# A change to a kernel

A Trainium2 kernel in Tile for eight cores. Each change is traced through the code before it is run; then its result is given, and at the end why.

## The inputs

From the reference program:

~~~python
D_MODEL = 1024
BATCH = 1
SEQ = 2048
DEPTH = 1
CHUNK = 64
D_MIX = D_MODEL
D_LRU = D_MIX // 2
D_ATTN = D_MIX - D_LRU
HEAD_DIM = 64
N_ATTN_HEADS = D_ATTN // HEAD_DIM
LRU_BLOCKS = 8
LRU_BLOCK_W = D_LRU // LRU_BLOCKS
CONV_W = 4
LRU_C = 8.0
Q_BLOCK = 128
N_IN = 2 * D_LRU + 4 * D_ATTN + N_ATTN_HEADS
DEEPNORM_ALPHA = (2.0 * DEPTH) ** 0.25
DEEPNORM_BETA = (8.0 * DEPTH) ** -0.25
LN_EPS = 1e-5
NEG_INF = -1e30
kernel_name = "hymba_rglru_fox_adaln_deepnorm"
_first_inputs = setup_float32
_narrow_inputs = setup_float32
~~~

The reference program's inputs, by name, type and shape, before any split over the cores:

~~~text
x: bfloat16 [1, 2048, 1024]
c: bfloat16 [1, 1024]
w_ada: bfloat16 [1, 1024, 3072]
b_ada: bfloat16 [1, 3072]
w_in: bfloat16 [1, 1024, 3080]
b_fgate: bfloat16 [1, 8]
conv_w: bfloat16 [1, 4, 512]
conv_b: bfloat16 [1, 512]
w_gate_a: bfloat16 [1, 8, 64, 64]
b_gate_a: bfloat16 [1, 512]
w_gate_x: bfloat16 [1, 8, 64, 64]
b_gate_x: bfloat16 [1, 512]
lru_lambda: bfloat16 [1, 512]
norm_lru: bfloat16 [1, 512]
norm_attn: bfloat16 [1, 512]
w_out: bfloat16 [1, 1024, 1024]
ln_gain: bfloat16 [1, 1024]
ln_bias: bfloat16 [1, 1024]
~~~

## The kernel

This version passes the check below.

~~~python
import math
from concourse import mybir, bass
from concourse.libnrt import PhysicalAddress, get_dma_mask_from_physical, logical_to_physical_core_id
AF = mybir.ActivationFunctionType
OP = mybir.AluOpType
AX = mybir.AxisListType
ET = mybir.EngineType
ALL = ("core_a", "core_b", "hbm")
NEG = -1e30
ALPHA = 2.0 ** 0.25
EPS = 1e-5
def input_shard_spec():
    return {
        "x": (None, ALL, None),
        "w_ada": (None, None, ALL),
        "b_ada": (None, ALL),
        "conv_w": (None, None, ALL),
        "conv_b": (None, ALL),
        "w_gate_a": (None, ALL, None, None),
        "b_gate_a": (None, ALL),
        "w_gate_x": (None, ALL, None, None),
        "b_gate_x": (None, ALL),
        "lru_lambda": (None, ALL),
        "norm_lru": (None, ALL),
        "norm_attn": (None, ALL),
    }
def kernel(tc, ins, outs):
    nc = tc.nc
    bf = mybir.dt.bfloat16
    f32 = mybir.dt.float32
    out = outs[0]
    G = [list(range(8))]
    V, S, P, T = nc.vector, nc.scalar, nc.gpsimd, nc.tensor
    with (
        tc.sbuf_pool(name="big", bufs=1) as big,
        tc.sbuf_pool(name="work", bufs=2) as work,
        tc.psum_pool(name="ps", bufs=2) as ps,
    ):
        every = [big.tile([128, 8, 8, 64], bf, name=f"every{j}") for j in range(4)]
        modall = big.tile([128, 8, 3], f32, name="modall")
        lfc = big.tile([128, 8, 2], f32, name="lfc")
        rml = big.tile([128, 8, 66], f32, name="rml")
        rma = [big.tile([64, 8, 128], bf, name=f"rma{t}") for t in range(2)]
        rsa = [big.tile([128, 8, 1], f32, name=f"rsa{t}") for t in range(2)]
        gath = [big.tile([128, 8, 1024], bf, name=f"gath{t}") for t in range(2)]
        def build(cc):
            s_ev, s_mod, s_lf, s_l, s_a, s_s, s_g = (
                cc.sems[0:4], cc.sems[4], cc.sems[5], cc.sems[6], cc.sems[7:9], cc.sems[9:11], cc.sems[11:19])
            def bcast(dst, src, sem, **kw):
                inc = cc.remote_dma_broadcast_einops(dst, src, remote_sem=sem, **kw)
                cc.wait_inc(sem, inc, acquire=[dst])
            S.preload_act_table_set("silu_and_others")
            cst = big.tile([8, 128], bf, name="cst")
            nc.sync.dma_start(out=cst[:], in_=ins["c"][0].rearrange("(k p) -> k p", k=8))
            xt = [big.tile([128, 1024], bf, name=f"xt{t}") for t in range(2)]
            nc.sync.dma_start(out=xt[0][:], in_=ins["x"][0, 0:128, :])
            wada = work.tile([128, 8, 384], bf, name="wada", tag="E", bufs=1)
            nc.sync.dma_start(out=wada[:], in_=ins["w_ada"][0].rearrange("(k p) n -> p k n", k=8))
            badas = big.tile([1, 384], bf, name="badas")
            nc.sync.dma_start(out=badas[:], in_=ins["b_ada"][:, :])
            nc.sync.dma_start(out=xt[1][:], in_=ins["x"][0, 128:256, :])
            pid = nc.sync.partition_id()
            wr = [big.tile([128, 8, 2, 64], bf, name=f"wr{m}") for m in range(3)]
            def load_w(m):
                for g in range(2):
                    src = ins["w_in"][0, :, bass.ds(pid * 64 + 512 * (2 * m + g), 64)]
                    nc.sync.dma_start(out=wr[m][:, :, g, :], in_=src.rearrange("(k p) f -> p k f", k=8))
            load_w(1)
            load_w(0)
            ident = big.tile([128, 128], bf, name="ident")
            P.memset(ident[:], 0.0)
            P.affine_select(out=ident[:], in_=ident[:], compare_op=OP.not_equal, fill=1.0, base=0,
                            pattern=[[-1, 128]], channel_multiplier=1)
            mhalf = big.tile([128, 8], f32, name="mhalf")
            P.memset(mhalf[:], -0.5)
            warm = big.tile([128, 512], bf, name="warm")
            V.memset(warm[:], 0.5)
            onesb = big.tile([128, 128], bf, name="onesb")
            V.memset(onesb[:], 1.0)
            onesf = big.tile([128, 128], f32, name="onesf")
            V.memset(onesf[:], 1.0)
            tiny = big.tile([128, 1], f32, name="tiny")
            V.memset(tiny[:], 1e-37)
            lnh = big.tile([128, 1], f32, name="lnh")
            V.memset(lnh[:], math.log(0.5))
            eps = big.tile([128, 1], f32, name="eps")
            V.memset(eps[:], EPS)
            zerob = big.tile([128, 128], bf, name="zerob")
            V.memset(zerob[:], 0.0)
            bones = big.tile([128, 2], bf, name="bones")
            V.memset(bones[:], 0.0)
            V.memset(bones[0:64, 0:1], 1.0)
            V.memset(bones[64:128, 1:2], 1.0)
            mones = big.tile([3, 128], bf, name="mones")
            V.memset(mones[:], -1.0)
            identf = big.tile([128, 128], f32, name="identf")
            P.tensor_copy(identf[:], ident[:])
            wf = big.tile([128, 8, 8], bf, name="wf")
            def keep_warm(n):
                pw = ps.tile([128, 2, 512], f32, name="pw", tag="w")
                for i in range(n):
                    T.matmul(pw[:, i % 2, :], onesb[:], warm[:], start=True, stop=True)
            cact = work.tile([8, 128], bf, name="cact")
            S.activation(cact[:], cst[:], AF.Silu)
            pc = ps.tile([128, 512], f32, name="pc", tag="pv")
            T.transpose(pc[:, 0:4].bitcast(bf), cact[:], ident[0:8, 0:8])
            cT = big.tile([128, 8], bf, name="cT")
            V.tensor_copy(cT[:], pc[:, 0:4].bitcast(bf))
            keep_warm(2)
            rs_, ag_ = [], []
            def ln_stats(t):
                st = work.tile([128, 2, 6], f32, name="st")
                for hh in range(2):
                    V.bn_stats(st[:, hh, :], xt[t][:, 512 * hh:512 * hh + 512])
                ag = work.tile([128, 2], f32, name="ag")
                V.bn_aggr(ag[:], st[:].rearrange("p a b -> p (a b)"))
                ve = work.tile([128, 1], f32, name="ve")
                V.tensor_scalar(ve[:], ag[:, 1:2], EPS, None, OP.add)
                rs = work.tile([128, 1], f32, name="rs")
                P.tensor_tensor(rs[:], ve[:], mhalf[:, 0:1], OP.pow)
                rs_.append(rs)
                ag_.append(ag)
            mine = [big.tile([128, 2, 8, 64], bf, name=f"mine{t}") for t in range(2)]
            def ln_apply(t):
                return ln_flip(ln_norm(t))
            def ln_norm(t):
                xh = work.tile([128, 1024], bf, name="xh", tag="xh", bufs=3)
                V.tensor_scalar(xh[:], xt[t][:], ag_[t][:, 0:1], rs_[t][:], OP.subtract, OP.mult)
                return xh
            def ln_flip(xh):
                pTs = []
                for kh in range(2):
                    pT = ps.tile([128, 2, 512], f32, name="pT", tag="w")[:, 0, :]
                    pTb = pT[:, 0:256].bitcast(bf).rearrange("p (k t) -> p k t", k=4)
                    for k in range(4):
                        kt = 4 * kh + k
                        T.transpose(pTb[:, k, :], xh[:, 128 * kt:128 * kt + 128], ident[:])
                    pTs.append(pTb.rearrange("p k (j t) -> p j k t", j=2))
                return pTs
            def ln_evac(t, pTs):
                V.tensor_copy(mine[t][:, :, 0:4, :], pTs[0])
                S.copy(mine[t][:, :, 4:8, :], pTs[1])
            def gather(t):
                for j in range(2):
                    bcast(every[2 * t + j][:], mine[t][:, j], s_ev[2 * t + j], repeat="R p k t -> S p R k t")
            ln_stats(0)
            pT0 = ln_apply(0)
            pm = ps.tile([128, 512], f32, name="pm", tag="pv")
            for i in range(3):
                for k in range(8):
                    T.matmul(pm[:, i:i + 1], wada[:, k, 128 * i:128 * i + 128], cT[:, k:k + 1],
                             start=(k == 0), stop=False)
                T.matmul(pm[:, i:i + 1], badas[:, 128 * i:128 * i + 128], onesb[0:1, 0:1],
                         start=False, stop=True)
            modc = big.tile([128, 3], f32, name="modc")
            V.tensor_copy(modc[:], pm[:, 0:3])
            keep_warm(8)
            bcast(modall[:], modc[:], s_mod, repeat="R p f -> S p R f")
            mod = modall[:].rearrange("p r i -> p (r i)")
            ln_evac(0, pT0)
            gather(0)
            P.memset(wf[:, 0, 0:1], 0.0)
            P.memset(wr[2][:, 0, 0, 0:1], 0.0)
            nc.sync.dma_start(out=wf[:], in_=ins["w_in"][0, :, 3072:3080].rearrange("(k p) f -> p k f", k=8))
            load_w(2)
            ln_stats(1)
            scl = big.tile([128, 8], f32, name="scl")
            V.tensor_scalar(scl[:], mod[:, 8:16], 1.0, None, OP.add)
            shb = big.tile([128, 8], bf, name="shb")
            V.tensor_copy(shb[:], mod[:, 0:8])
            gtb = big.tile([128, 8], bf, name="gtb")
            V.tensor_copy(gtb[:], mod[:, 16:24])
            wm = [big.tile([128, 8, 128], bf, name=f"wm{m}") for m in range(3)]
            bcol = big.tile([128, 3], f32, name="bcol")
            def modulate(m):
                for k in range(8):
                    V.tensor_scalar(wm[m][:, k, :], wr[m][:, k].rearrange("p g f -> p (g f)"), scl[:, k:k + 1], None,
                                    OP.mult)
            def wbias(m):
                pb = ps.tile([128, 512], f32, name="pb", tag="pv")
                for k in range(8):
                    T.matmul(pb[:, 0:1], wr[m][:, k].rearrange("p g f -> p (g f)"),
                             shb[:, k:k + 1], start=(k == 0), stop=(k == 7))
                V.tensor_copy(bcol[:, m:m + 1], pb[:, 0:1])
            qa = big.tile([128, 2048], bf, name="qa")
            ka = big.tile([128, 2048], bf, name="ka")
            xrB = big.tile([128, 1027], bf, name="xrB")
            sz = big.tile([128, 1024], bf, name="sz")
            vza = big.tile([128, 2048], bf, name="vza")
            def tok(ap, j):
                return ap.rearrange("p (r j t) -> p r j t", j=4, t=64)[:, :, j, :]
            def inproj_steps(j, m, tag=None, hold=None):
                tag = tag or ("s" if m < 2 else "pv")
                if tag == "w":
                    pj = ps.tile([128, 2, 512], f32, name="pjw", tag=tag)[:, 0, :]
                else:
                    pj = ps.tile([128, 512], f32, name="pj", tag=tag)
                for k in range(8):
                    T.matmul(pj[:], wm[m][:, k, :], every[j][:, :, k, :], start=(k == 0), stop=(k == 7))
                    if k % 2 and k < 7:
                        yield
                if hold is None:
                    evac(j, m, pj)
                else:
                    hold.append(lambda: evac(j, m, pj))
            def evac(j, m, pj):
                pv3 = pj[:].rearrange("p (r t) -> p r t", r=8)
                if m == 0:
                    for h in range(2):
                        sl = slice(64 * h, 64 * h + 64)
                        V.tensor_scalar(tok(xrB[sl, 3:1027], j), pv3[0:64, 4 * h:4 * h + 4, :], bcol[0:64, 0:1], None,
                                        OP.add)
                    for h in range(2):
                        sl = slice(64 * h, 64 * h + 64)
                        S.activation(tok(sz[sl, :], j), pv3[64:128, 4 * h:4 * h + 4, :], AF.Silu,
                                     bias=bcol[64:128, 0:1])
                elif m == 1:
                    V.tensor_scalar(tok(qa[0:64, :], j), pv3[0:64], bcol[0:64, 1:2], 0.125, OP.add, OP.mult)
                    V.tensor_scalar(tok(ka[0:64, :], j), pv3[64:128], bcol[64:128, 1:2], None, OP.add)
                else:
                    S.activation(tok(vza[0:64, :], j), pv3[0:64], AF.Identity, bias=bcol[0:64, 2:3])
                    S.activation(tok(vza[64:128, :], j), pv3[64:128], AF.Silu, bias=bcol[64:128, 2:3])
            def inproj(j, m, **kw):
                for _ in inproj_steps(j, m, **kw):
                    pass
            modulate(1)
            wbias(1)
            gateb = big.tile([128, 1024], bf, name="gateb")
            for n in range(2):
                pgt = ps.tile([128, 512], f32, name="pgt", tag="s")
                for k in range(4):
                    T.matmul(pgt[:, 128 * k:128 * k + 128],
                             gtb[:, 4 * n + k:4 * n + k + 1].to_broadcast([128, 128]), ident[:], start=True, stop=True)
                S.copy(gateb[:, 512 * n:512 * n + 512], pgt[:])
            xh1 = ln_norm(1)
            first = inproj_steps(0, 1)
            for _ in range(3):
                next(first)
            pT1 = ln_flip(xh1)
            ln_evac(1, pT1)
            next(first, None)
            gather(1)
            modulate(0)
            wbias(0)
            inproj(1, 1)
            triU = big.tile([128, 128], f32, name="triU")
            P.affine_select(out=triU[:], in_=onesf[:], compare_op=OP.is_ge, fill=0.0, base=0,
                            pattern=[[1, 128]], channel_multiplier=-1)
            maskqk = big.tile([128, 128], bf, name="maskqk")
            P.affine_select(out=maskqk[:], in_=zerob[:], compare_op=OP.is_ge, fill=NEG, base=0,
                            pattern=[[-1, 128]], channel_multiplier=1)
            maskkq = big.tile([128, 128], bf, name="maskkq")
            P.affine_select(out=maskkq[:], in_=zerob[:], compare_op=OP.is_ge, fill=NEG, base=0,
                            pattern=[[1, 128]], channel_multiplier=-1)
            wga = big.tile([128, 128], bf, name="wga")
            wgx = big.tile([128, 128], bf, name="wgx")
            P.memset(wga[:], 0.0)
            P.memset(wgx[:], 0.0)
            P.memset(qa[64:128, :], 0.0)
            P.memset(ka[64:128, :], 1.0)
            P.memset(xrB[0:64, 0:3], 0.0)
            bfg = big.tile([128, 8], bf, name="bfg")
            nc.sync.dma_start(out=bfg[:], in_=ins["b_fgate"][0].partition_broadcast(128))
            prow = big.tile([10, 2, 64], bf, name="prow")
            nc.sync.dma_start(out=prow[0:4, 0, :], in_=ins["conv_w"][0])
            for i, n in enumerate(["conv_b", "b_gate_a", "b_gate_x", "lru_lambda", "norm_lru", "norm_attn"]):
                nc.sync.dma_start(out=prow[4 + i:5 + i, 0, :], in_=ins[n][:, :])
            for h in range(2):
                sl = slice(64 * h, 64 * h + 64)
                nc.sync.dma_start(out=wga[sl, sl], in_=ins["w_gate_a"][0, 0])
                nc.sync.dma_start(out=wgx[sl, sl], in_=ins["w_gate_x"][0, 0])
            nc.sync.dma_start(out=qa[64:67, :], in_=mones[:].unsqueeze(1).to_broadcast([3, 16, 128]))
            P.tensor_copy(prow[:, 1, :], prow[:, 0, :])
            wfm = big.tile([128, 8, 8], bf, name="wfm")
            V.tensor_tensor(wfm[:], wf[:], scl[:].unsqueeze(2).to_broadcast([128, 8, 8]), OP.mult)
            inproj(0, 0)
            lfo = big.tile([128, 8, 2], f32, name="lfo")
            pf = ps.tile([128, 512], f32, name="pf", tag="pv")
            for k in range(8):
                T.matmul(pf[:, 16:24], shb[:, k:k + 1].to_broadcast([128, 128]), wf[:, k, :],
                         start=(k == 0), stop=(k == 7), skip_group_check=True)
            for t in range(2):
                for j in range(2):
                    for k in range(8):
                        T.matmul(pf[64 * j:64 * j + 64, 8 * t:8 * t + 8], mine[t][:, j, k, :], wfm[:, k, :],
                                 start=(k == 0), stop=(k == 7), skip_group_check=True)
            fz = work.tile([128, 2, 8], f32, name="fz")
            bff = work.tile([128, 8], f32, name="bff")
            V.tensor_tensor(bff[:], pf[:, 16:24], bfg[:], OP.add)
            V.tensor_tensor(fz[:], pf[:, 0:16].rearrange("p (t h) -> p t h", t=2),
                            bff[:].unsqueeze(1).to_broadcast([128, 2, 8]), OP.add)
            fab = work.tile([128, 2, 8], f32, name="fab")
            V.scalar_tensor_tensor(fab[:], fz[:], -1.0, fz[:], OP.mult, OP.max)
            S.preload_act_table_set("natural_log_exp_and_others")
            S.activation(fab[:], fab[:], AF.Exp, scale=-1.0)
            S.activation(fab[:], fab[:], AF.Ln, bias=1.0)
            V.scalar_tensor_tensor(lfo[:].rearrange("p h t -> p t h"), fz[:], 0.0, fab[:], OP.min, OP.subtract)
            bcast(lfc[:], lfo[:], s_lf, rearrange="R p S t -> S p R t")
            inproj(2, 1)
            lf2 = lfc[:].rearrange("p r t -> p (r t)")
            cs = work.tile([128, 16], f32, name="cs")
            V.tensor_tensor_scan(cs[:], onesf[:, 0:16], lf2, 0.0, OP.mult, OP.add)
            cx = work.tile([128, 16], f32, name="cx")
            V.tensor_tensor(cx[:], cs[:], lf2, OP.subtract)
            held = []
            inproj(3, 1, tag="w", hold=held)
            pd = ps.tile([128, 512], f32, name="pd", tag="pv")
            T.matmul(pd[:, 0:16], triU[:], lf2, start=True, stop=False)
            T.matmul(pd[:, 0:16], onesf[:], cx[:], start=False, stop=True)
            dd = work.tile([128, 16], f32, name="dd")
            V.tensor_copy(dd[:], pd[:, 0:16])
            d3 = work.tile([128, 3, 16], bf, name="d3")
            V.tensor_copy(d3[:, 0, :], dd[:])
            V.tensor_tensor(dd[:], dd[:], d3[:, 0, :], OP.subtract)
            V.tensor_copy(d3[:, 1, :], dd[:])
            V.tensor_tensor(dd[:], dd[:], d3[:, 1, :], OP.subtract)
            V.tensor_copy(d3[:, 2, :], dd[:])
            pp = ps.tile([128, 512], f32, name="pp", tag="pv")
            T.transpose(pp[:, 0:5].bitcast(bf), prow[:].rearrange("r h c -> r (h c)"), ident[0:10, 0:10])
            pcol = big.tile([128, 10], f32, name="pcol")
            V.tensor_copy(pcol[:], pp[:, 0:5].bitcast(bf))
            cw, cb, lam = pcol[:, 0:4], pcol[:, 4:5], pcol[:, 7:8]
            sp = big.tile([128, 8], f32, name="sp")
            V.scalar_tensor_tensor(sp[:, 0:1], lam, -1.0, lam, OP.mult, OP.max)
            V.tensor_scalar(sp[:, 3:4], lam, -1.0, 0.0, OP.mult, OP.max)
            S.activation(sp[:, 1:2], sp[:, 0:1], AF.Exp, scale=-1.0)
            S.activation(sp[:, 2:3], sp[:, 1:2], AF.Ln, bias=1.0)
            S.preload_act_table_set("silu_and_others")
            part = inproj_steps(1, 0)
            for _ in range(3):
                next(part)
            pdt = ps.tile([128, 512], f32, name="pdt", tag="pv")
            pdb = pdt[0:48, 0:64].bitcast(bf)
            T.transpose(pdb, d3[:].rearrange("p s c -> p (s c)"), ident[:])
            drow = work.tile([48, 128], bf, name="drow")
            V.tensor_copy(drow[:], pdb)
            for s in range(3):
                nc.sync.dma_start(out=ka[64 + s:65 + s, :], in_=drow[16 * s:16 * s + 16, :])
                nc.scalar.dma_start(out=qa[67 + s:68 + s, :], in_=drow[16 * s:16 * s + 16, :])
            held[0]()
            next(part, None)
            wbias(2)
            V.tensor_tensor(sp[:, 4:5], sp[:, 3:4], sp[:, 2:3], OP.add)
            sp4 = big.tile([128, 4], f32, name="sp4")
            V.tensor_scalar(sp4[:, 0:1], sp[:, 4:5], 4.0, None, OP.mult)
            V.tensor_scalar(sp4[:, 1:2], sp[:, 4:5], -4.0, None, OP.mult)
            V.tensor_scalar(sp4[:, 2:3], sp[:, 4:5], -8.0, None, OP.mult)
            hb = big.tile([128, 2], f32, name="hb")
            V.tensor_scalar(hb[:], pcol[:, 5:7], 0.5, None, OP.mult)
            dg = big.tile([128, 4, 128], bf, name="dg")
            for k in range(4):
                V.tensor_scalar(dg[:, k, :], ident[:], cw[:, k:k + 1], None, OP.mult)
            inproj(2, 0)
            modulate(2)
            inproj(3, 0, tag="pv")
            V.tensor_copy(xrB[64:128, 0:3], xrB[0:64, 1024:1027])
            va = big.tile([128, 16, 128], bf, name="va")
            P.memset(va[:, :, 0:64], 1.0)
            xa = [big.tile([128, 1024], f32, name=f"xa{t}") for t in range(2)]
            for t in range(2):
                P.tensor_scalar(xa[t][:], xt[t][:], ALPHA, None, OP.mult)
            wo = big.tile([128, 8, 1024], bf, name="wo")
            wov = ins["w_out"][0].rearrange("(k p) n -> p k n", k=8)
            nc.sync.dma_start(out=wo[:, 0:4], in_=wov[:, 0:4])
            nc.sync.dma_start(out=wo[:, 4:8], in_=wov[:, 4:8])
            gainb = big.tile([128, 1024], bf, name="gainb")
            biasb = big.tile([128, 1024], bf, name="biasb")
            nc.sync.dma_start(out=gainb[:], in_=ins["ln_gain"][0].partition_broadcast(128))
            nc.sync.dma_start(out=biasb[:], in_=ins["ln_bias"][0].partition_broadcast(128))
            msl = big.tile([128, 8, 66], f32, name="msl")
            mslb = msl[:].bitcast(bf)
            msa = [big.tile([128, 8, 128], bf, name=f"msa{t}") for t in range(2)]
            qsa = [big.tile([128, 8, 1], f32, name=f"qsa{t}") for t in range(2)]
            ysq = work.tile([128, 2048], bf, name="ysq", tag="E", bufs=1)
            def sel(ap, t, g, lo):
                return ap.rearrange("p (s t i) -> p s t i", t=2, i=128)[:, 4 * g + lo:4 * g + 4, t, :]
            def rowmax(t, g):
                nm = work.tile([128, 4], bf, name="nm")
                for i in range(4):
                    qt = 8 * g + 2 * i + t
                    nk = 128 * (qt + 1)
                    nch = (nk + 511) // 512
                    nmt = work.tile([128, 4], f32, name="nmt")
                    for ch in range(nch):
                        w = min(512, nk - 512 * ch)
                        sp_ = ps.tile([128, 512], f32, name="s1", tag="s")
                        last = ch == nch - 1
                        T.matmul(sp_[:, 0:w], qa[:, 128 * qt:128 * qt + 128], ka[:, 512 * ch:512 * ch + w],
                                 start=True, stop=not last)
                        if last:
                            T.matmul(sp_[:, w - 128:w], ident[:], maskqk[:], start=False, stop=True)
                        V.tensor_reduce(nmt[:, ch:ch + 1], sp_[:, 0:w], axis=AX.X, op=OP.max, negate=True)
                        if last:
                            V.tensor_reduce(nm[:, i:i + 1], nmt[:, 0:nch], axis=AX.X, op=OP.min)
                        yield
                pmr = ps.tile([128, 512], f32, name="pmr", tag="s")
                for i in range(4):
                    T.matmul(pmr[96:97, 128 * i:128 * i + 128], nm[:, i:i + 1], ident[:], start=True, stop=True)
                S.copy(sel(qa[96:97, :], t, g, 0), pmr[96:97, :].rearrange("p (s i) -> p s i", s=4))
            def key_pairs(t, g):
                kmax = 8 * g + 6 + t
                kt = 0
                while kt <= kmax:
                    lo = max(0, (kt - t - 8 * g + 1) // 2)
                    pair = [kt]
                    if kt + 1 <= kmax and max(0, (kt + 2 - t - 8 * g) // 2) == lo:
                        pair.append(kt + 1)
                    yield t, g, pair, lo, kmax
                    kt += len(pair)
            def scores(t, g, pair, lo, kmax):
                n = 128 * (4 - lo)
                st2 = ps.tile([128, 2, 512], f32, name="st2", tag="w")
                for a, k in enumerate(pair):
                    diag = k >= 8 * g + t and (k - t) % 2 == 0
                    T.matmul(st2[:, a, 0:n], ka[:, 128 * k:128 * k + 128], sel(qa[:], t, g, lo),
                             start=True, stop=not diag)
                    if diag:
                        T.matmul(st2[:, a, 0:128], ident[:], maskkq[:], start=False, stop=True)
                pt = work.tile([128, 2, 512], bf, name="pt", bufs=4)
                S.activation(pt[:, 0:len(pair), 0:n], st2[:, 0:len(pair), 0:n], AF.Exp)
                return pt
            pvas = {}
            later, now = [], [0]
            def catch_up(i):
                while later and later[0][0] <= i:
                    later.pop(0)[1]()
            def values(t, g, pair, lo, kmax, pt):
                n = 128 * (4 - lo)
                if pair[0] == 0:
                    pvas[t, g] = ps.tile([128, 512], f32, name="pva", tag="pv")
                pva = pvas[t, g]
                for a, k in enumerate(pair):
                    T.matmul(pva[:, 512 - n:512], va[:, k, :], pt[:, a, 0:n], start=(k == 0), stop=(k == kmax),
                             skip_group_check=True)
                return pair[-1] == kmax
            def epilogue(t, g):
                pva = pvas[t, g]
                rc = work.tile([128, 512], f32, name="rc", bufs=1)
                S.activation(rc[64:128, :], pva[0:64, :], AF.Ln)
                S.activation(rc[64:128, :], rc[64:128, :], AF.Exp, scale=-1.0)
                later.append((now[0] + (1 if g else 2), lambda: gated(t, g, pva, rc)))
            def gated(t, g, pva, rc):
                final = (t, g) == (1, 1)
                ya = work.tile([128, 512], bf, name="ya")
                V.tensor_tensor(ya[64:128, :], pva[64:128, :], rc[64:128, :], OP.mult)
                yv = ya[64:128, :].rearrange("p (s i) -> p s i", s=4)
                if final:
                    S.activation(sel(ysq[64:128, :], t, g, 0), yv, AF.Square)
                else:
                    V.tensor_tensor(sel(ysq[64:128, :], t, g, 0), yv, yv, OP.mult)
                V.tensor_tensor(msa[t][64:128, 4 * g:4 * g + 4, :], yv, sel(vza[64:128, :], t, g, 0), OP.mult)
            def steps(f, n):
                for _ in range(n):
                    next(f, None)
            def rest(f):
                for _ in f:
                    pass
            def sumsq(dst, lo, ts, tag="s"):
                pss = ps.tile([128, 512], f32, name="pss", tag=tag)
                for c, t in enumerate(ts):
                    for s in range(8):
                        T.matmul(pss[:, 8 * c + s:8 * c + s + 1],
                                 ysq[lo:lo + 64, 256 * s + 128 * t:256 * s + 128 * t + 128],
                                 onesb[lo:lo + 64, 0:1], start=True, stop=True)
                V.tensor_copy(dst, pss[:, 0:8 * len(ts)].rearrange("p (c s) -> p s c", s=8))
            def exchange_lru():
                sumsq(msl[:, :, 64:66], 0, (0, 1))
                bcast(rml[:], msl[:], s_l, rearrange="R p S f -> S p R f")
            def exchange(t):
                bcast(rma[t][:], msa[t][64:128], s_a[t], rearrange="R p S f -> S p R f")
                sumsq(qsa[t][:], 64, (t,), "s" if t == 0 else "pv")
                bcast(rsa[t][:], qsa[t][:], s_s[t], rearrange="R p S f -> S p R f")
            def gating():
                for k in range(8):
                    P.tensor_tensor(wo[:, k, :], wo[:, k, :], gateb[:], OP.mult)
                    yield
            def pairs(dst, src):
                sv = src.rearrange("p (a h) f -> p a h f", h=2)
                for h in range(2):
                    V.tensor_copy(dst[64 * h:64 * h + 64], sv[:, :, h, :])
            def early(t):
                yl = work.tile([128, 4, 128], bf, name="yl", bufs=1)
                pairs(yl, rml[64 * t:64 * t + 64].bitcast(bf)[:, :, 0:128])
                r1 = work.tile([128, 1], f32, name="r1")
                V.tensor_reduce(r1[:], rml[:, :, 64 + t:65 + t].rearrange("p r c -> p c r"), axis=AX.X, op=OP.add)
                S.activation(r1[:], r1[:], AF.Ln, scale=1.0 / 512, bias=eps[:])
                S.activation(r1[:], r1[:], AF.Exp, scale=-0.5)
                yield
                for n in range(2):
                    sl = slice(512 * n, 512 * n + 512)
                    if t == 0:
                        pq = ps.tile([128, 512], f32, name="pq", tag="s")
                    else:
                        pq = ps.tile([128, 2, 512], f32, name="pq2", tag="w")[:, 0, :]
                    for k in range(4):
                        T.matmul(pq[:], yl[:, k, :], wo[:, k, sl], start=(k == 0), stop=(k == 3))
                    V.scalar_tensor_tensor(xa[t][:, sl], pq[:], r1[:], xa[t][:, sl], OP.mult, OP.add)
                    yield
            def late(t, yo):
                yp = work.tile([128, 4, 128], bf, name="yp", bufs=1)
                pairs(yp, rma[t][:])
                ss = work.tile([128, 2], f32, name="ss")
                V.tensor_reduce(ss[:, 0:1], rsa[t][:].rearrange("p r c -> p c r"), axis=AX.X, op=OP.add)
                gg = work.tile([128, 2], f32, name="gg")
                S.activation(gg[:, 0:1], ss[:, 0:1], AF.Ln, scale=1.0 / 512, bias=eps[:])
                S.activation(gg[:, 0:1], gg[:, 0:1], AF.Exp, scale=0.5)
                V.tensor_scalar(ss[:, 1:2], ss[:, 0:1], EPS / 512, EPS * EPS, OP.mult, OP.add)
                po = [ps.tile([128, 512], f32, name=f"po{n}", tag="s") for n in range(2)]
                for n in range(2):
                    T.matmul(po[n][:], onesb[:], warm[:], start=True, stop=True)
                yield
                S.activation(po[0][:], xa[t][:, 0:512], AF.Identity, scale=gg[:, 0:1])
                V.tensor_scalar(po[1][:], xa[t][:, 512:1024], gg[:, 0:1], None, OP.mult)
                yield
                st = work.tile([128, 2, 6], f32, name="st3")
                for n in range(2):
                    sl = slice(512 * n, 512 * n + 512)
                    for k in range(4):
                        T.matmul(po[n][:], yp[:, k, :], wo[:, 4 + k, sl], start=False, stop=(k == 3),
                                 skip_group_check=True)
                    V.bn_stats(st[:, n, :], po[n][:])
                    yield
                ag = work.tile([128, 2], f32, name="ag3")
                V.bn_aggr(ag[:], st[:].rearrange("p a b -> p (a b)"))
                rs = work.tile([128, 1], f32, name="rs3")
                S.activation(rs[:], ag[:, 1:2], AF.Ln, bias=ss[:, 1:2])
                S.activation(rs[:], rs[:], AF.Exp, scale=-0.5)
                nmr = work.tile([128, 1], f32, name="nmr")
                V.scalar_tensor_tensor(nmr[:], ag[:, 0:1], -1.0, rs[:], OP.mult, OP.mult)
                xn = work.tile([128, 1024], bf, name="xn", tag="xh", bufs=3)
                V.tensor_scalar(xn[:, 512:1024], po[1][:], ag[:, 0:1], rs[:], OP.subtract, OP.mult)
                def affine(qs):
                    for q in qs:
                        sl = slice(256 * q, 256 * q + 256)
                        V.tensor_tensor(xn[:, sl], xn[:, sl], gainb[:, sl], OP.mult)
                    for q in qs:
                        sl = slice(256 * q, 256 * q + 256)
                        V.tensor_tensor(yo[:, sl], xn[:, sl], biasb[:, sl], OP.add)
                if t == 0:
                    affine((2, 3))
                    yield
                    S.activation(xn[:, 0:512], po[0][:], AF.Identity, scale=rs[:], bias=nmr[:])
                    yield
                else:
                    S.activation(xn[:, 0:512], po[0][:], AF.Identity, scale=rs[:], bias=nmr[:])
                    affine((2,))
                    affine((3,))
                affine((0, 1))
            def collect(t, yo, cols, sems):
                for arm in tc.SwitchCoreId([ET.Pool, ET.SP], n=128):
                    lr = arm.logical % 8
                    base = arm.logical - lr
                    ph = [logical_to_physical_core_id(base + r, arm.node_id_4, trn_type="TRN2") for r in range(8)]
                    masks = [get_dma_mask_from_physical(p, ph[0]) for p in ph]
                    pa = PhysicalAddress.from_phys(ph[0])
                    ov = out[0].rearrange("(r t p) d -> t p r d", t=2, p=128)[t]
                    for c, sem in zip(cols, sems):
                        cc.remote_dma(gath[t][:, lr, c], yo[:, c], remote_sem=sem, pid=pa.pnc, routing_id=pa.rid,
                                      dma_engine_mask=masks[lr])
                        if lr == 0:
                            cc.wait_inc(sem, sum(bin(m).count("1") for m in masks), acquire=[gath[t][:, :, c]])
                            nc.sync.dma_start(out=ov[:, :, c], in_=gath[t][:, :, c])
            rm00, rm01, rm10, rm11 = rowmax(0, 0), rowmax(0, 1), rowmax(1, 0), rowmax(1, 1)
            tiles = (x for r in (rm00, rm01, rm10, rm11) for x in r)
            for _ in inproj_steps(0, 2):
                pass
            xc = big.tile([128, 1024], bf, name="xc")
            pcv = ps.tile([128, 2, 512], f32, name="pcv", tag="w")
            for n in range(2):
                for k in range(4):
                    T.matmul(pcv[:, n, :], dg[:, k, :], xrB[:, 512 * n + k:512 * n + k + 512],
                             start=(k == 0), stop=(k == 3))
            S.activation(xc[:], pcv[:].rearrange("p a b -> p (a b)"), AF.Identity, bias=cb)
            steps(tiles, 2)
            for _ in inproj_steps(1, 2):
                steps(tiles, 1)
            tg = []
            for gi, wg in enumerate((wga, wgx)):
                pg = ps.tile([128, 2, 512], f32, name="pg", tag="w")
                for n in range(2):
                    T.matmul(pg[:, n, :], wg[:], xc[:, 512 * n:512 * n + 512], start=True, stop=True)
                if gi == 0:
                    tt = work.tile([128, 1024], f32, name="tr", tag="L", bufs=3)
                else:
                    tt = work.tile([128, 1024], bf, name="ti", tag="xh", bufs=3)
                S.activation(tt[:], pg[:].rearrange("p a b -> p (a b)"), AF.Tanh, bias=hb[:, gi:gi + 1], scale=0.5)
                tg.append(tt)
                steps(tiles, 1)
            th = big.tile([128, 1024], bf, name="th")
            S.activation(th[:], tg[0][:], AF.Tanh, scale=sp4[:, 0:1], bias=sp4[:, 0:1])
            for j in (2, 3):
                for _ in inproj_steps(j, 2):
                    steps(tiles, 1)
                steps(tiles, 2)
            S.preload_act_table_set("natural_log_exp_and_others")
            a2 = big.tile([128, 1024], bf, name="a2")
            la = work.tile([128, 1024], f32, name="la", tag="L", bufs=3)
            lm = work.tile([128, 1024], f32, name="lm", tag="L", bufs=3)
            hs = big.tile([128, 1024], bf, name="hs")
            hini = work.tile([128, 1], f32, name="hini")
            def vtrans():
                for hv in range(2):
                    pvt = ps.tile([128, 512], f32, name="pvt", tag="pv")
                    pvb = pvt[:].bitcast(bf)[:, 0:512].rearrange("p (c f) -> p c f", c=8)
                    for c in range(8):
                        T.transpose(pvb[:, c, :], vza[0:64, 1024 * hv + 128 * c:1024 * hv + 128 * c + 128],
                                    ident[0:64, 0:64])
                    V.tensor_copy(va[:, 8 * hv:8 * hv + 8, 64:128], pvb)
                V.tensor_scalar(vza[64:128, :], vza[64:128, :], pcol[64:128, 9:10], None, OP.mult)
            def lru():
                S.activation(la[:], tg[0][:], AF.Exp, scale=sp4[:, 1:2], bias=sp4[:, 1:2])
                P.tensor_tensor(a2[:], la[:], la[:], OP.mult)
                P.tensor_tensor(tg[1][:], tg[1][:], xc[:], OP.mult)
                P.tensor_tensor(tg[1][:], tg[1][:], xc[:], OP.add)
                P.tensor_scalar(sz[:], sz[:], pcol[:, 8:9], None, OP.mult)
                yield
                V.tensor_scalar(a2[:], a2[:], 1.0, None, OP.add)
                V.tensor_tensor(a2[:], a2[:], th[:], OP.mult)
                yield
                S.activation(lm[:], a2[:], AF.Ln, bias=tiny[:])
                S.activation(a2[:], lm[:], AF.Exp, scale=0.5, bias=lnh[:])
                yield
                V.tensor_tensor(a2[:], a2[:], tg[1][:], OP.mult)
                V.tensor_tensor_scan(hs[0:64, :], la[0:64, :], a2[0:64, :], 0.0, OP.mult, OP.add)
                yield
                V.tensor_copy(hini[64:128, :], hs[0:64, 1023:1024])
                V.tensor_tensor_scan(hs[64:128, :], la[64:128, :], a2[64:128, :], hini[64:128, :], OP.mult, OP.add)
                yield
                for h in range(2):
                    sl = slice(64 * h, 64 * h + 64)
                    S.activation(ysq[0:64, 1024 * h:1024 * h + 1024], hs[sl, :], AF.Square)
                    for t in range(2):
                        hv = hs[sl, :].rearrange("p (s t i) -> p s t i", t=2, i=128)[:, :, t, :]
                        zv = sz[sl, :].rearrange("p (s t i) -> p s t i", t=2, i=128)[:, :, t, :]
                        V.tensor_tensor(mslb[64 * t:64 * t + 64, 4 * h:4 * h + 4, 0:128], hv, zv, OP.mult)
                    yield
            L = lru()
            yo = [work.tile([128, 1024], bf, name=f"yo{t}", bufs=1) for t in range(2)]
            C = gating()
            E0, E1, L0, L1 = early(0), early(1), late(0, yo[0]), late(1, yo[1])
            stream = [p for tg_ in ((0, 0), (0, 1), (1, 0), (1, 1)) for p in key_pairs(*tg_)]
            fill = {
                0: [(L, 1), (tiles, 2)], 1: [(tiles, 2)], 2: [(tiles, 3), (L, 1)], 3: [(L, 1), (tiles, 3)],
                4: [(L, 1), (C, 2)], 5: [(L, 1), (C, 1)], 6: [(C, 1)],
                7: [(L, 1), (C, 1)], 8: [(L, 1), (tiles, 2), (C, 1)], 9: [(tiles, 2), (C, 1)],
                10: [(tiles, 2), (C, 1)], 11: [(tiles, 2)], 12: [(tiles, 2)],
                13: [(tiles, 2), (E0, 1)], 14: [(tiles, 20)], 15: [(E0, 1)], 16: [(E0, 1)],
                18: [(L0, 1)], 19: [(L0, 1)], 20: [(L0, 1), (E1, 1)],
                21: [(L0, 1)],
            }
            queue = []
            def drain_one():
                p, pt = queue.pop(0)
                if values(*p, pt):
                    epilogue(p[0], p[1])
            for i, p in enumerate(stream):
                now[0] = i
                queue.append((p, scores(*p)))
                if i == 1:
                    vtrans()
                if len(queue) > 2:
                    drain_one()
                if i == 10:
                    exchange_lru()
                if i == 15:
                    exchange(0)
                for f, n in fill.get(i, []):
                    steps(f, n)
                catch_up(i)
            quarters = [slice(256 * c, 256 * c + 256) for c in (2, 3, 0, 1)]
            drain_one()
            steps(L0, 1)
            drain_one()
            steps(L0, 1)
            steps(E1, 1)
            catch_up(99)
            rest(L0)
            keep_warm(4)
            exchange(1)
            rest(E1)
            collect(0, yo[0], quarters, s_g[0:4])
            keep_warm(9)
            rest(L1)
            collect(1, yo[1], quarters, s_g[4:8])
        shared = [e[:] for e in every] + [modall[:], lfc[:]] + [rml[:]] + [r[:] for r in rma + rsa] + [g[:] for g in gath]
        with tc.collective(replica_groups=G, shared_outs=shared, sems=19) as cc:
            with tc.manual_schedule(engines={ET.PE, ET.Activation, ET.DVE, ET.Pool, ET.SP}):
                build(cc)
~~~

## The check

Each version is built for the chip and then run in the instruction-level simulator with its race detector on. The run must end, and the outputs must be finite and agree with the reference within bounds. A version can fail by a data race, a semaphore race, a deadlock, NaN or inf, wrong values, a read of memory that it has not written, or a refusal by the build. The simulator fills memory that was never written with NaN and refuses most reads of bytes that still belong to an earlier tile. Tile gives a tile its slot at its first write; tiles of one tag take their slots in the order in which the code first writes them, while other ready work may be reordered; a deadlock over slots is found when the kernel is built.

## Change 1, to the kernel above

~~~diff
--- before.py
+++ after.py
@@ -486,16 +486,27 @@
                 S.activation(r1[:], r1[:], AF.Ln, scale=1.0 / 512, bias=eps[:])
                 S.activation(r1[:], r1[:], AF.Exp, scale=-0.5)
                 yield
+                pqs = []
                 for n in range(2):
                     sl = slice(512 * n, 512 * n + 512)
                     if t == 0:
                         pq = ps.tile([128, 512], f32, name="pq", tag="s")
                     else:
-                        pq = ps.tile([128, 2, 512], f32, name="pq2", tag="w")[:, 0, :]
+                        if n == 0:
+                            pq2 = ps.tile([128, 2, 512], f32, name="pq2", tag="w")
+                        pq = pq2[:, n, :]
                     for k in range(4):
                         T.matmul(pq[:], yl[:, k, :], wo[:, k, sl], start=(k == 0), stop=(k == 3))
-                    V.scalar_tensor_tensor(xa[t][:, sl], pq[:], r1[:], xa[t][:, sl], OP.mult, OP.add)
+                    pqs.append(pq)
+                    if t == 0:
+                        V.scalar_tensor_tensor(xa[t][:, sl], pq[:], r1[:], xa[t][:, sl], OP.mult, OP.add)
+                        yield
+                if t == 1:
                     yield
+                    for n in range(2):
+                        sl = slice(512 * n, 512 * n + 512)
+                        V.scalar_tensor_tensor(xa[t][:, sl], pqs[n][:], r1[:], xa[t][:, sl], OP.mult, OP.add)
+                        yield
             def late(t, yo):
                 yp = work.tile([128, 4, 128], bf, name="yp", bufs=1)
                 pairs(yp, rma[t][:])
@@ -529,23 +540,27 @@
                 V.scalar_tensor_tensor(nmr[:], ag[:, 0:1], -1.0, rs[:], OP.mult, OP.mult)
                 xn = work.tile([128, 1024], bf, name="xn", tag="xh", bufs=3)
                 V.tensor_scalar(xn[:, 512:1024], po[1][:], ag[:, 0:1], rs[:], OP.subtract, OP.mult)
-                def affine(qs):
+                def affine(qs, op, eng=V):
                     for q in qs:
                         sl = slice(256 * q, 256 * q + 256)
-                        V.tensor_tensor(xn[:, sl], xn[:, sl], gainb[:, sl], OP.mult)
-                    for q in qs:
-                        sl = slice(256 * q, 256 * q + 256)
-                        V.tensor_tensor(yo[:, sl], xn[:, sl], biasb[:, sl], OP.add)
+                        if op == OP.mult:
+                            eng.tensor_tensor(xn[:, sl], xn[:, sl], gainb[:, sl], OP.mult)
+                        else:
+                            eng.tensor_tensor(yo[:, sl], xn[:, sl], biasb[:, sl], OP.add)
                 if t == 0:
-                    affine((2, 3))
+                    affine((2, 3), OP.mult)
                     yield
+                    affine((2, 3), OP.add)
                     S.activation(xn[:, 0:512], po[0][:], AF.Identity, scale=rs[:], bias=nmr[:])
                     yield
+                    affine((0, 1), OP.mult, P)
+                    affine((0, 1), OP.add, P)
                 else:
                     S.activation(xn[:, 0:512], po[0][:], AF.Identity, scale=rs[:], bias=nmr[:])
-                    affine((2,))
-                    affine((3,))
-                affine((0, 1))
+                    affine((2, 3), OP.mult)
+                    affine((2, 3), OP.add)
+                    affine((0, 1), OP.mult)
+                    affine((0, 1), OP.add)
             def collect(t, yo, cols, sems):
                 for arm in tc.SwitchCoreId([ET.Pool, ET.SP], n=128):
                     lr = arm.logical % 8
@@ -671,12 +686,14 @@
             drain_one()
             steps(L0, 1)
             drain_one()
-            steps(L0, 1)
             steps(E1, 1)
             catch_up(99)
+            steps(L0, 1)
+            keep_warm(2)
+            exchange(1)
             rest(L0)
-            keep_warm(4)
-            exchange(1)
+            steps(E1, 1)
+            steps(L1, 1)
             rest(E1)
             collect(0, yo[0], quarters, s_g[0:4])
             keep_warm(9)
~~~

### Trace

**Step 1. The diff, hunk by hunk.**
- `early`: for t=1 both halves go into one two-bank tile `pq2` (tag "w"). The two `scalar_tensor_tensor` evacuations move behind a new `yield`. The t=0 path keeps its shape.
- `late`/`affine`: it gains `op` and `eng`. For t=0 the add of quarters 2,3 moves one step later, and quarters 0,1 run on `P`. For t=1 all quarters stay on `V`.
- Tail: `steps(E1, 1)` and `catch_up(99)` come before the second `steps(L0, 1)`. `keep_warm(2)` and `exchange(1)` come before `rest(L0)`. `steps(E1, 1)` and `steps(L1, 1)` come before `rest(E1)`.

**Step 2. Generator positions.** `key_pairs` yields 4 pairs for (0,0): [0],[1,2],[3,4],[5,6]. It yields 8 for (0,1), 4 for (1,0) and 8 for (1,1), so i runs 0..23 with two entries left in `queue`.
E0 steps at 13, 15, 16: statistics, n=0, n=1. Its `yield` sits inside `if t == 0:`, so the trips are as before, and `xa[0]` is complete before L0 starts at 18.
L0 takes 18 (po tiles), 19 (scaled `xa`), 20 (n=0), 21 (n=1). The first tail step reaches the `yield` after the gain product of quarters 2,3.
E1 now has four yields. Step 20 does `yl` and `r1`, the tail step does the eight matmuls, the next does evacuation n=0, and `rest(E1)` does n=1. No piece is skipped.

**Step 3. Is `pq2` bound and legal?** On n=0 the name is assigned; on n=1 `pq2[:, 1, :]` uses the same tile. Each half is 512 fp32, one 2 KiB bank, so each matmul group stays in one bank and the two groups have separate zero regions (the Trainium skill's PSUM page gives a zero region as one bank times the quadrants written). `pqs[n][:]` selects bank n. The later `scalar_tensor_tensor` has one PSUM tensor input and two SBUF inputs (`r1`, `xa`), which is legal.

**Step 4. Could tag "w" lock up?** There are two slots. After i=23 they hold st2 for pairs 22 and 23. `pq2` is first written after the second `drain_one()`, and takes the slot of st2(22), whose only reader, the `AF.Exp`, was issued earlier. `keep_warm(2)` takes the slot of st2(23) in the same way. The next "w" tile is the `pw` of `keep_warm(9)`. By then the older tiles are `pq2` and a `pw` that nothing reads, so at least one slot is free as soon as the warm matmuls finish. Even if it had to take `pq2`'s, the last reader is evacuation n=1 in `rest(E1)`, written earlier, and that reader needs no PE work after `keep_warm(9)`. There is no cycle.

**Step 5. Could L1's `po` tiles lock up tag "s"?** `steps(L1, 1)` writes two "s" tiles. The two preceding ones are L0's `po0` and `po1`. Last readers: `S.activation(xn[:, 0:512], po[0][:]...)` in the second tail step, and `V.tensor_scalar(xn[:, 512:1024], po[1][:]...)` in the first. Both precede. `exchange(1)` uses "pv" for `sumsq`. There the older tiles are pva(1,0), gated at i=19, and pva(1,1), whose `gated` ran in `catch_up(99)`. Both are released before it matters.

**Step 6. Single-buffer work tags.** `yp` has `bufs=1`: L1's `pairs` rewrites it after L0's eight matmuls, done at steps 20 and 21. `yl` has one buffer and E1 is its last user. `ss` and `gg` have two, and L0's values were consumed before L1 allocates. `xn` uses "xh" with three buffers: order xh0, xh1, ti, xn0, xn1. xn1 is first written only in `rest(L1)` and can take xh1's slot, long dead. None conflicts.

**Step 7. Is the data of `exchange(1)` ready where it now stands?** It reads `msa[1][64:128]` and `ysq[64:128]`. `epilogue(1,1)` is run by the second `drain_one()`, and appends `gated(1,1)`. `catch_up(99)` then runs `gated(1,1)`, writing `msa[1]` columns 4..7 and `ysq`; both are before `exchange(1)`. Moving `steps(L0, 1)` after `catch_up` only places one add and one activation in between. `sumsq` writes `qsa[1]` before its broadcast.

**Step 8. Does V waiting for remote data create a ring?** `steps(L1, 1)` puts `pairs(yp, rma[1][:])` on V ahead of evacuation n=1 of E1. V then waits for `s_a[1]`, and the later reduce for `s_s[1]`. What feeds those increments on every core is `exchange(1)`: `gated`, `sumsq`, its `V.tensor_copy`, and the two broadcasts. All are written before the L1 step on each core, and none depends on E1's evacuations. `wait_inc` pairs are unchanged in number and semaphore, each semaphore used once. No ring and no shared count.

**Step 9. Pool's new work.** `P` runs `tensor_tensor` on `xn`, `gainb`, `biasb`, `yo`: all SBUF bf16, all written. The GPSIMD page forbids only PSUM here, and no operand is PSUM. The activation into `xn[:, 0:512]` stands before; Tile tracks ACT to Pool. The mult then add are consecutive Pool instructions on the same partitions, so each Q7 core reads its own 16 partitions. The skill's warning about a different core's partitions does not reach this pair, and tracked dependencies cover it besides.
If the waits of `exchange(1)` sit on Pool, Pool stalls there and the affine runs later. Nothing the exchange needs comes from that affine.

**Step 10. Is `yo[0]` complete when `collect(0, ...)` sends it?** Columns 512:1024 come from V: mult in the first tail step, add in the second. Columns 0:512 come from Pool in `rest(L0)`. `cc.remote_dma(gath[t][:, lr, c], yo[:, c], ...)` is issued later. Issue order on Pool is not completion, so the question is whether a same-queue write is awaited. The DMA's read of a tracked tile gets a dependency on its producer, whichever engine that is; Tile supplies that semaphore. How it appears inside the switch arms is not printed, but the earlier V-written quarters needed the same edge.

**Step 11. L1's accumulation.** The warm matmul sets the bits of both `po` banks. The activation and `tensor_scalar` that seed them run only in `rest(L1)`, after `rest(E1)` has completed both halves of `xa[1]`. No other matmul enters those slots between: `keep_warm(9)` is tag "w". The seeds and the `start=False` matmuls therefore add as before. For t=1 `affine` covers 2,3 then 0,1, mult before add each time, with the same arithmetic.

**Step 12. Weighing.** No fault is found. The riskiest new access is Pool writing `yo[0][:, 0:512]` just ahead of the remote DMA issued in `collect(0, yo[0], quarters, s_g[0:4])`. It is closed by `yo[:, c]` being a tracked tile operand of `cc.remote_dma`. Second is the held `pq2`, closed by its being one tile, which leaves the other "w" slot for the `pw` tiles. The forecast is a pass, with some residue for the Pool edge.

Verdict before the run: it passes the check (chance of passing: 86 in 100).

### Result

The version passed the check.

## Why change 1 passed

A near version deadlocked:

~~~text
concourse.bass_interp.DeadlockException: Deadlock detected!
Tile pw_1257 (needed by I-1258, InstMatmult from kernel.py::102) is waiting for a slot of tag 'w' of pool 'ps' (bufs=2); all of that tag's slots are held by pq2_1240, pq2_1245.
If the tiles on a line above must be live at the same time, raise bufs= for their tag or give some of them another tag.
Core 0, ins I-1259, InstMatmult from kernel.py::102 deadlocked waiting for instruction I-1258, InstMatmult from kernel.py::102 to start in instruction I-1259
Core 0, ins I-1263, InstMatmult from kernel.py::462 deadlocked waiting for instruction I-1259, InstMatmult from kernel.py::102 to start in instruction I-1263
[cut]
~~~

From that version to this one:

~~~diff
--- before.py
+++ after.py
@@ -493,5 +493,7 @@
                         pq = ps.tile([128, 512], f32, name="pq", tag="s")
                     else:
-                        pq = ps.tile([128, 2, 512], f32, name="pq2", tag="w")[:, 0, :]
+                        if n == 0:
+                            pq2 = ps.tile([128, 2, 512], f32, name="pq2", tag="w")
+                        pq = pq2[:, n, :]
                     for k in range(4):
                         T.matmul(pq[:], yl[:, k, :], wo[:, k, sl], start=(k == 0), stop=(k == 3))
~~~

The place most likely to break was tag "w" of pool `ps`, which has two slots. E1's eight matmuls now run in one step, while their evacuations, `V.scalar_tensor_tensor(xa[t][:, sl], pqs[n][:], ...)`, come one and two E1 steps later. `keep_warm(2)` and `exchange(1)` stand between. The lines `if n == 0:` and `pq = pq2[:, n, :]` keep both halves in one tile, so one slot stays free for `pw`.

The near version made a `pq2` per half. Its message says `pw_1257` waits while all slots are "held by pq2_1240, pq2_1245", so the message shows both slots taken. Tile releases a slot only after every access of its tile, and here the evacuations had not run.

The rest of the ring is read from the code. The `sumsq` matmuls of `exchange(1)` follow `keep_warm(2)` on the tensor engine; I-1263, waiting for I-1259, is likely one of them. On the vector engine `V.tensor_copy(dst, pss...)` waits for those matmuls, and E1's evacuations stand behind it. Nothing can then free a `pq2`.

In the kernel before the change each half was evacuated in its own step, with no `pw` between a half's matmuls and its evacuation, so two tiles did no harm. Tile found the near version's cycle while building, so nothing of it reaches a chip; a chip run of the passing version is not run.

The trace in hindsight. The forecast was right. Step 4 decided it: `pq2` takes one "w" slot and the `pw` of `keep_warm(2)` the other. It did not spell out that two `pq2` tiles would have closed a ring through `sumsq`; step 8 traced the vector side without the tensor queue order.

Step 7 is false at "only places one add and one activation in between": `affine((2, 3), OP.add)` issues two adds, with one activation, and `keep_warm(2)` also stands before `exchange(1)`. The conclusion is unaffected.

Step 9's "If the waits of `exchange(1)` sit on Pool" was a guess: a default `cc.wait_inc` executes nothing and holds no engine. Step 10 rested on builder behaviour inside the switch arms that is not printed. The pass settles, for the simulator only, the doubts about Pool's writes and `collect`.

To carry over. When a change delays the evacuation of PSUM tiles past other writers of the same tag, count the slots held at each later first write, and check whether the evacuation is queued behind work that itself waits for that write.
